# A change to a kernel

A Trainium2 kernel in raw Bass. Each change is traced through the code before it is run; then its result is given, and at the end why.

## The inputs

From the reference program:

~~~python
D_MODEL = 1024
BATCH = 1
SEQ = 256
DEPTH = 1
DEC_BATCH = 8
DEC_SEQ = 4
PAST_LEN = 1024
PAGE_SIZE = 128
MIX_W = D_MODEL
POOL_W = MIX_W // 2
POOL_WINDOWS = (2, 4, 8, 16)
N_POOL_GROUPS = 4
POOL_GW = POOL_W // N_POOL_GROUPS
POOL_STATE = 15
ATT_W = MIX_W - POOL_W
HEAD_DIM = 128
N_HEADS = ATT_W // HEAD_DIM
IDX_HEADS = 8
IDX_DIM = 64
TOPK_MAX = 256
ROPE_THETA = 10000.0
Q_BLOCK = 128
N_KEYS = 128
N_EXPERTS = N_KEYS * N_KEYS
PEER_HEADS = 8
PEER_TOPK = 16
PEER_QDIM = 256
PEER_HALF = PEER_QDIM // 2
PEER_BLOCK = 128
EPS = 1e-6
SPLIT_SIZES = (POOL_W, N_HEADS * HEAD_DIM, HEAD_DIM, HEAD_DIM, IDX_HEADS * IDX_DIM, IDX_DIM, IDX_HEADS)
IN_W = POOL_W + N_HEADS * HEAD_DIM + 2 * HEAD_DIM + IDX_HEADS * IDX_DIM + IDX_DIM + IDX_HEADS
kernel_name = "hybrid_pool_dsa_peer_step"
_drawn_inputs = setup_inputs
def setup_inputs(seed: int = 0) -> dict:
    key = jax.random.key(seed)
    ks = jax.random.split(key, 24)
    f32 = jnp.float32
    n_pages = PAST_LEN // PAGE_SIZE
    n_used = DEC_BATCH * n_pages
    n_pool = (n_used * 5 + 3) // 4
    nrm = lambda k, shape, s: jax.random.normal(k, shape, f32) * s
    perm = jax.random.permutation(ks[0], n_pool)[:n_used]
    return {
        "x_prompt": nrm(ks[1], (BATCH, SEQ, D_MODEL), 1.0),
        "x_sample": nrm(ks[2], (DEC_BATCH, DEC_SEQ, D_MODEL), 1.0),
        "cache_k": nrm(ks[3], (DEPTH, n_pool, PAGE_SIZE, HEAD_DIM), 1.0),
        "cache_v": nrm(ks[4], (DEPTH, n_pool, PAGE_SIZE, HEAD_DIM), 1.0),
        "cache_ik": nrm(ks[5], (DEPTH, n_pool, PAGE_SIZE, IDX_DIM), 1.0),
        "state_pool": nrm(ks[6], (DEPTH, DEC_BATCH, POOL_STATE, POOL_W), 1.0),
        "page_table": perm.reshape(DEC_BATCH, n_pages).astype(jnp.int32),
        "norm1_g": 1.0 + nrm(ks[7], (DEPTH, D_MODEL), 0.02),
        "w_in": nrm(ks[8], (DEPTH, D_MODEL, IN_W), D_MODEL ** -0.5),
        "q_norm_g": 1.0 + nrm(ks[9], (DEPTH, HEAD_DIM), 0.02),
        "k_norm_g": 1.0 + nrm(ks[10], (DEPTH, HEAD_DIM), 0.02),
        "w_pool": nrm(ks[11], (DEPTH, N_POOL_GROUPS, POOL_GW, POOL_GW), POOL_GW ** -0.5),
        "pool_scale": 1.0 + nrm(ks[12], (DEPTH, POOL_W), 0.1),
        "w_o": nrm(ks[13], (DEPTH, MIX_W, D_MODEL), MIX_W ** -0.5),
        "norm2_g": 1.0 + nrm(ks[14], (DEPTH, D_MODEL), 0.02),
        "w_pq": nrm(ks[15], (DEPTH, D_MODEL, PEER_HEADS * PEER_QDIM), D_MODEL ** -0.5),
        "sub_keys": nrm(ks[16], (DEPTH, PEER_HEADS, 2, N_KEYS, PEER_HALF), PEER_HALF ** -0.5),
        "expert_u": nrm(ks[17], (DEPTH, N_EXPERTS, D_MODEL), D_MODEL ** -0.5),
        "expert_v": nrm(ks[18], (DEPTH, N_EXPERTS, D_MODEL), 0.35),
    }
def setup_inputs(seed=0):
    import zlib
    import numpy as np
    out = dict(_drawn_inputs(seed))
    spreads = {}
    factors = {'q_norm_g': 5.968, 'norm2_g': 2.8}
    for name, (base, spread) in spreads.items():
        noise = np.random.default_rng([zlib.crc32(name.encode()), seed]).standard_normal(out[name].shape)
        drawn = base * np.exp(spread * noise) if base else spread * noise
        out[name] = __import__('jax').numpy.asarray(drawn.astype(out[name].dtype))
    for name, factor in factors.items():
        out[name] = (out[name] * factor).astype(out[name].dtype)
    return out
~~~

## The kernel

This version passes the check below. Parts that the changes do not touch are left out, as marked.

~~~python
from contextlib import ExitStack
import numpy as np
import concourse.bass as bass
from concourse import mybir
ALU = mybir.AluOpType
ACT = mybir.ActivationFunctionType
AX = mybir.AxisListType.X
F32 = mybir.dt.float32
F32R = mybir.dt.float32r
BF16 = mybir.dt.bfloat16
I32 = mybir.dt.int32
U32 = mybir.dt.uint32
P = 128
# ... lines 14 to 19 left out
def shape_constants(SEQ, DB, DS, PAST, NH, HD, IH, ID, NST):
# ... lines 21 to 33 left out
    for g, w in enumerate(WINDOWS):
        for t in range(SEQ):
            lo = max(0, t + 1 - w)
            band[lo:t + 1, g, t] = 1.0 / min(t + 1, w)
# ... lines 38 to 50 left out
    for g in range(DB // 4):
        for j in range(4):
            for h in range(IH):
                for s in range(DS):
                    row = 32 * j + h * DS + s
                    fold[(4 * g + j) * DS + s, g, row] = 1.0
                    own[row, g, 4 * g + j] = 1.0
# ... lines 58 to 60 left out
class Named(dict):
    def __init__(self, nc, ctx):
        self.nc, self.ctx = nc, ctx
    def __missing__(self, name):
        self[name] = self.ctx.enter_context(self.nc.semaphore(name))
        return self[name]
def hybrid_kernel(nc, x_t, cache_kt, cache_v, cache_ikt, state_pool, page_table, gain_cols, head_gains,
# ... lines 68 to 72 left out
    SEQ = k_prompt.shape[2]
    DS = k_sample.shape[2]
    D = x_t.shape[0] * x_t.shape[1]
# ... lines 76 to 81 left out
    NH = (D - PW) // HD
    NK = keys_t.shape[2]
    RH = keys_t.shape[1] // 2
# ... lines 85 to 87 left out
    TK = 16
    KC = D // P
    NS = DB * DS
# ... lines 91 to 96 left out
    RSLOTS = 2 * RH
# ... lines 98 to 102 left out
    assert max(WINDOWS) <= 16 and 4 * ZQ == IN_W and O_Q <= 2 * ZQ <= O_IQ and PW <= 2 * ZQ
    assert SEQ == 2 * P and NS == 32 and D == 8 * P and PAGE == P and HD == P and NK == P and NG == 4
    assert DS == 4 and DB == 8 and IH == 8 and ID == 64 and NH == 4 and RH == 8 and NPG == 8
    ctx = ExitStack()
    psum = ctx.enter_context(nc.psum_tensor("psum", [P, 8, BANK], F32))
# ... lines 108 to 110 left out
    def at(name, off, shape, dt=F32):
        n = int(np.prod(shape[1:])) * (2 if dt == BF16 else 4)
        assert off * 4 + n <= WORDS * 4, (name, off, n, WORDS)
        high[0] = max(high[0], off * 4 + n)
        return nc.alloc_sbuf_tensor_at(name, shape, dt, offset=base + off * 4)
    cur = [0]
    def take(name, shape, dt=F32):
        n = (int(np.prod(shape[1:])) * (2 if dt == BF16 else 4) + 31) // 32 * 8
        t = at(name, cur[0], shape, dt)
        cur[0] += n
        return t
# ... lines 122 to 124 left out
    NU = NK
# ... lines 126 to 131 left out
    dots = take("dots", [P, NS])
    a_s = take("a_s", [P, NS])
    F0 = cur[0]
    kT = take("kT", [P, DB, PAST])
    ikT = at("ikT", F0, [ID, DB, PAST])
    w_o_sb = at("w_o_sb", F0, [P, 8, 2, 4, P])
# ... lines 138 to 141 left out
    v_cache = at("v_cache", W0, [P, DB, NPG, HD])
    cur[0] = W0
# ... lines 144 to 157 left out
    assert cur[0] <= W0 + DB * NPG * HD <= W0 + 3 * KC * ZQ
    cur[0] = W0 + DB * NPG * HD
    SLICES = 4
    EARLY = 1
    assert cur[0] + (EARLY + 1) * KC * P <= W0 + 3 * KC * ZQ
    diag1 = at("diag1", cur[0] + EARLY * KC * P, [P, IH, P])
    w_slice = take("w_slice", [P, SLICES, KC, P])
    rwork = at("rwork", cur[0], [P, 2, 4, NK])
    probT_s = at("probT_s", cur[0], [P, NPG, P])
    prob_p = take("prob_p", [P, NH, SEQ])
    sr_s = at("sr_s", cur[0], [P, 4, NK])
    h_rows = at("h_rows", cur[0], [NS, D])
# ... lines 170 to 172 left out
    assert cur[0] <= Z0
    cur[0] = Z0
# ... lines 175 to 177 left out
    iqT = at("iqT", A1, [P, IH // 2, SEQ])
    ikT_p = at("ikT_p", A1 + IH // 2 * SEQ, [P, SEQ])
    sq2 = at("sq2", A1, [P, KC, NT])
# ... lines 181 to 184 left out
    assert cur[0] <= F0 + NK * NT
    cur[0] = F0 + NK * NT
    hT = at("hT", cur[0], [P, KC, NT])
    catT = take("catT", [P, KC, NT])
    sq = at("sq", cur[0], [P, KC, NT])
    log_s = at("log_s", cur[0], [P, 2, KEYS])
    rel_s = take("rel_s", [P, 2, KEYS])
    bias_s = at("bias_s", cur[0], [NS, KEYS], BF16)
# ... lines 193 to 196 left out
    assert cur[0] <= F0 + NK * NT + 8 * D
    cur[0] = F0 + NK * NT + 8 * D
    q_s = take("q_s", [P, DB, 8, DS])
    iq_s = take("iq_s", [64, DB, IH, DS])
    q_ring = at("q_ring", cur[0], [P, 2, SEQ])
# ... lines 202 to 208 left out
    pnew = take("pnew", [P, 2, NS])
    assert cur[0] <= F0 + NK * NT + 10 * D
    cur[0] = F0 + NK * NT + 10 * D
    rope_tmp = take("rope_tmp", [P, 4, (NH + 1) * HD // 2])
    head_sq = take("head_sq", [P, NH + 1, HD])
    idx_tmp = take("idx_tmp", [P, 4, (IH + 1) * ID // 2])
    gain5 = take("gain5", [P, NH + 1, HD])
    rope = take("rope", [P, 3, HD + ID])
    iota = take("iota", [P, P])
    assert cur[0] <= F0 + NK * NT + 10 * D + 2 * KC * NT
    cur[0] = F0 + NK * NT + 10 * D + 2 * KC * NT
    pages = take("pages", [1, DB * NPG], I32)
    iw = take("iw", [P, 3, IH])
    own = take("own", [P, 2, DB])
    causal_new = take("causal_new", [NS, DS])
    ones = take("ones", [P, P])
    sr = at("sr", Z0, [P, 2, RSLOTS, NK])
    T0 = F0 + 10496
    cur[0] = T0
    hit = take("hit", [P, RH * TK, TK], BF16)
    picked = take("picked", [P, RH * TK, TK])
    cand = take("cand", [P, 2, 2, TK, TK])
    slots = take("slots", [P, 3, 3, RH, TK])
    assert cur[0] <= W0 + DB * NPG * HD
    cur[0] = Z0 + 2 * RSLOTS * NK
    sv = take("sv", [P, 3, RSLOTS, TK])
    fv = take("fv", [P, 3, RH, TK])
    q_rows = take("q_rows", [P, 2, P])
    assert cur[0] <= Z0 + 3 * IN_W
    cur[0] = D0
    si = take("si", [P, 3, RSLOTS, TK], U32)
    fi = take("fi", [P, 3, RH, TK], U32)
    q_tr = take("q_tr", [P, 2, P])
    assert cur[0] <= F0 + NK * NT
# ... lines 243 to 248 stand in the diff
    w_lo = take("w_lo", [P, RING, KC, P], F32R)
    w_hi = take("w_hi", [P, RING, KC, P], F32R)
    NB = 4
    ag_hi = at("ag_hi", cur[0], [P, RING, SEQ], F32R)
    ag_lo = at("ag_lo", cur[0] + RING * SEQ, [P, 2, SEQ], F32R)
    j_hot = take("j_hot", [P, 2, NB, P])
    i_hot = take("i_hot", [P, 2, NB, NU])
    H0 = cur[0]
    h_hi = take("h_hi", [P, KC, SEQ], F32R)
    h_lo = take("h_lo", [P, KC, SEQ], F32R)
    cur[0] = H0
    x_res = take("x_res", [P, KC, NT])
    a_diag = take("a_diag", [P, NS, NS])
    eye = take("eye", [P, NS, NS], BF16)
    y_rows = take("y_rows", [P, 2, P])
    assert cur[0] <= H0 + 2 * KC * SEQ
    iota_ps = psum[:, 0, 0:P]
    fab_ps = psum[:, 0, P:P + 2 * RH * TK].rearrange("p (c n) -> p c n", c=2)
    top_ps = psum[:, 0, 3 * P:3 * P + 3 * RH].rearrange("p (t h) -> p t h", t=3)
    sum_ps = psum[:, 0, 3 * P + 3 * RH:3 * P + 6 * RH].rearrange("p (t h) -> p t h", t=3)
    sib_ps = psum[:, 1, 0:RSLOTS * TK].rearrange("p (r a) -> p r a", a=TK)
    fab_int = psum[:, 1, RSLOTS * TK:RSLOTS * TK + 2 * RH * TK].bitcast(U32).rearrange("p (c n) -> p c n", c=2)
    eq_ps = psum[:, 1, :].rearrange("p (b i) -> p b i", b=NB)
    x1_save = nc.dram_tensor("x1_save", [P, KC, NT], F32, kind="Internal").ap()
    h_save = nc.dram_tensor("h_save", [NS, D], F32, kind="Internal").ap()
# ... lines 274 to 280 stand in the diff
        shape = list(a.shape)
        shape[axis] = n
        return a.to_broadcast(shape)
    FRONT = 16
    SPAN = (P, SEQ)
    W_IK = (24, 24, 16)
    K_SP = 44
    K_POOL = DB * NPG - K_SP
# ... lines 289 to 307 stand in the diff
    early_loads = [
        (rope[0:NS, 2, :], c_rope[SEQ:NT, :]), (rope[:, 0:2, :], c_rope[0:SEQ, :].rearrange("(t p) c -> p t c", p=P)),
        (fold[:], c_fold), (causal_new[:], c_causal_new), (own[:], c_own), (iota[:], c_iota),
        (gain5[:], head_gains),
    ]
    late_loads = [
        (band0[:], c_band[0:P, :, 0:REACH]), (band1[:], c_band[P:SEQ, :, P:SEQ]), (band_state[:], c_band_state),
        (band_new[:], c_band_new), (w_pool_sb[:], w_pool[0].rearrange("g c n -> c g n")),
        (state_sb[:], state_pool[0].rearrange("b r d -> (b r) d")),
        (causal[:], c_causal.rearrange("(t p) c -> p t c", p=P)),
    ]
    ORDER = (2, 0, 1)
    def page_loads(eng, first, cache, dst, width, sem, pages_n):
        with eng.Fori(0, pages_n // 4) as i:
            pg = [eng.value_load(pages[0:1, bass.ds(4 * i + (first + u), 1)], min_val=0, max_val=NPOOL - 1)
                  for u in range(4)]
            for u in range(4):
                eng.dma_start(dst[:, bass.ds((4 * i + (first + u)) * width, width)],
                              cache[0, bass.ds(pg[u], 1), :, :].rearrange("a p d -> (a p) d")).then_inc(sem, 16)
    def ik_loads(eng, first, n, sem="ik_in"):
# ... lines 328 to 333 stand in the diff
        act.wait_ge(S["rs_psum"], 4 * q4 + 4)
        for t in range(2):
            a = copy(sr[:, t, 4 * q4:4 * q4 + 4, :].rearrange("p a b -> p (a b)"), psum[:, 4 + t, :])
        a.then_inc(S["rs_copied"], 1)
    with nc.Block() as block:
        @block.sync
        def _(sp):
            for k in range(0, KC, 2):
                sp.dma_start(xT[:, k:k + 2, :], x_t[:, k:k + 2, :]).then_inc(S[f"x_in{k // 2}"], 16)
            sp.dma_start(ident[:], c_ident).then_inc(S["ident_in"], 16)
            for k in range(KC):
                sp.dma_start(w_most[:, k], w_in_blocks[k, :, 0:3, :]).then_inc(S[f"w_in_in{k}"], 16)
                sp.dma_start(w_rest[:, k], w_in_blocks[k, :, 3, :]).then_inc(S[f"w_in_in{k}"], 16)
            sp.wait_ge(S["gains_in"], 16 * len(gain_loads))
# ... lines 348 to 351 left out
            def load_slice(q):
# ... lines 353 to 355 left out
                elif old >= Q_PQ:
                    sp.wait_ge(S["rq_psum"], old - Q_PQ + 1)
                elif old >= 4:
                    sp.wait_ge(S["wo_psum"], 2 * (old - 4) + 2)
                elif old >= 0:
# ... lines 361 to 363 left out
            def k_loads(first, n):
                page_loads(sp, first, cache_kt, kT[:].rearrange("p b k -> p (b k)"), PAGE, S["k_in"], n)
# ... lines 366 to 393 left out
                    sp.dma_start(dst, z[0:n, t, col:col + w]).then_inc(S["rows_out"], 16)
            sp.dma_start(pool_prompt[0, 0], z[P - NST:P, 1, 0:PW]).then_inc(S["rows_out"], 16)
            for b in range(DB):
                sp.dma_start(pool_sample[0, b, NST - DS:NST, :], z[b * DS:(b + 1) * DS, 2, 0:PW]
                             ).then_inc(S["rows_out"], 16)
            for q in range(12, 14):
                load_slice(q)
            sp.wait_ge(S["log_g_done"], 2)
            for i in range(4):
                load_slice(14 + i)
                for q in (2 * i, 2 * i + 1):
                    sp.dma_start(w_o_sb[:, q].rearrange("p a k j -> p (a k) j"), w_o_half[q]).then_inc(S["w_o_in"], 16)
            for q in range(18, Q_SAMPLE):
                load_slice(q)
# ... lines 408 to 416 stand in the diff
            for q in range(Q_SAMPLE, Q_SAMPLE + SLICES):
                load_slice(q)
            for n in range(FRONT):
                sp.wait_ge(S["prod_done"], n + 1)
                load_u(n + RING, n % RING)
                if n % 3 == 1 and n < 9:
                    q = Q_SAMPLE + SLICES * (n // 3 + 1)
                    for i in range(SLICES):
                        load_slice(q + i)
                if n == 8:
                    sp.wait_ge(S["rows_copied"], 2)
                    sp.dma_start(h_save, h_rows[:]).then_inc(S["h_saved"], 16)
                if n == 11:
                    sp.dma_start(x1_save, xT[:]).then_inc(S["x1_saved"], 16)
            with sp.Fori(FRONT // RING + 1, G_AT // RING) as m:
                for s in range(RING):
                    sp.wait_ge(S["prod_done"], RING * m + (s - RING + 1))
                    load_u(RING * m + s, s)
            def load_h(u):
                if u == 0:
                    sp.wait_ge(S["eidx_ready"], 1)
                if u >= 2:
# ... lines 439 to 453 stand in the diff
            for c in range(0, KC, 2):
                sp.wait_ge(S["y_added"], c + 3)
                sp.dma_start(y_t[:, c:c + 2, 0:SEQ], x_res[:, c:c + 2, 0:SEQ]).then_inc(S["out_done"], 16)
            sp.wait_ge(S["out_done"], 16 * (2 + KC // 2))
        @block.tensor
        def _(pe):
            def tr(out, in_):
                n = in_.shape[0]
                return pe.transpose(out, in_, ident[0:n, 0:n])
            pe.wait_ge(S["ones_set"], 1)
            for c in range(KC):
                pe.wait_ge(S["sq_ready"], c + 1)
                mm = pe.matmul(psum[:, 4, 0:NT], ones[:, :], sq[:, c, :], start=(c == 0), stop=(c == KC - 1))
            mm.then_inc(S["ssq_done"], 1)
# ... lines 468 to 473 left out
            def z_prompt(i, first=0, last=KC):
                if i >= 4 and first == 0:
                    pe.wait_ge(S["zp_copied"], i - 3)
                for k in range(first, last):
# ... lines 478 to 493 left out
            def scores_s(g, q, keys, new, banks):
                for lo, w, bank in ((0, BANK, banks[0]), (BANK, BANK, banks[1]), (PAST, DS, banks[2])):
                    for j in range(4):
                        k = new(4 * g + j) if lo == PAST else keys(4 * g + j)[:, lo:lo + w]
# ... lines 498 to 531 left out
            for lo, w, bank in ((0, BANK, 0), (BANK, BANK, 1), (PAST, DS, 2)):
                for g in range(2):
                    mm = pe.matmul(psum[0:NS, bank, 0:w], w_fold[:, g, :], rel_s[:, g, lo:lo + w],
# ... lines 535 to 666 left out
            def rq(r, first=0, last=KC):
                if first == 0:
# ... lines 669 to 673 left out
                for k in range(first, last):
# ... lines 675 to 692 left out
            def sample_spread(g):
# ... lines 694 to 696 left out
                for lo, w, bank in ((0, BANK, 2), (BANK, BANK, 3), (PAST, DS, 6 + g)):
                    mm = pe.matmul(psum[:, bank, 0:w], fold16[:, g, :], bias_s[:, lo:lo + w], start=True, stop=True)
# ... lines 699 to 802 left out
            def low_in(n):
                if n < LO_FROM:
                    pe.wait_ge(S["w_lo_ready"], n + 1)
                else:
                    pe.wait_ge(S["w_lo_dve"], n - LO_FROM + 1)
            def prod_u(s, n, free=True, late=False):
                pe.wait_ge(S["w_hi_ready"], n + 1)
                if late:
                    low_in(n)
                else:
                    pe.wait_ge(S["w_lo_ready"], n + 1)
# ... lines 814 to 816 left out
                for c in range(KC):
                    for a, b in ((w_hi, h_hi), (w_hi, h_lo), (w_lo, h_hi)):
# ... lines 819 to 821 left out
                mm.then_inc(S["prod_done"], 1)
# ... lines 823 to 843 left out
            with pe.Fori(FRONT // RING, SLOTS_AT // RING) as m:
                for s in range(RING):
                    prod_u(s, RING * m + s)
            for t in range(3):
                pe.wait_ge(S["slots_ready"], t + 1)
                m = P if t < 2 else 2 * TK
                for a in range(3):
                    mm = tr(psum[0:m, SLOT_BANKS[t], a * P:(a + 1) * P],
                            slots[:, t, a].rearrange("p h k -> p (h k)")[:, 0:m])
                mm.then_inc(S["slots_psum"], 1)
            with pe.Fori(SLOTS_AT // RING, G_AT // RING) as m:
                for s in range(RING):
                    prod_u(s, RING * m + s)
            pe.wait_ge(S["slots_copied"], 3)
            for s in range(RING):
                prod_u(s, G_AT + s)
                spread(s, s, s >= 2)
            with pe.Fori(G_AT // RING + 1, G_END // RING) as m:
                for s in range(RING):
                    prod_u(s, RING * m + s)
                    spread(s, RING * m + (s - G_AT))
            for n in range(G_END, NU):
# ... lines 866 to 871 stand in the diff
                pe.wait_ge(S["ag_lo_ready"], v + 1)
                if first:
                    pe.wait_ge(S["g_done"], G_STEPS)
                for c in range(KC):
# ... lines 876 to 883 stand in the diff
                        mm.then_inc(S["y_psum"], 1)
                if not last:
                    mm.then_inc(S["prod_done"], 1)
# ... lines 887 to 896 stand in the diff
                for u in range(NS):
                    if ROW_AT[u] == NU + v:
                        expert_rows(u)
                if v == NU - 3:
                    pe.wait_ge(S["rows_copied"], 3)
                    for a in range(2):
                        mm = tr(psum[:, 3, a * P:(a + 1) * P], y_rows[:, a, :])
                    mm.then_inc(S["rows_turned"], 1)
                prod_v(v, first=(v == 0), last=(v == NU - 1))
        @block.scalar
        def _(act):
            def copy(out, in_):
                return act.activation(out, in_, ACT.Copy)
            for c in range(KC):
# ... lines 911 to 986 left out
            def copy_pT(t):
# ... lines 988 to 990 left out
                lo = 1 - t
                copy(probT[:, NH * lo:2 * NH, :].rearrange("p a b -> p (a b)"),
                     psum[:, 2 + lo:4, :].rearrange("p a b -> p (a b)")).then_inc(S["pT_copied"], 1)
# ... lines 994 to 1017 left out
            def split_w(s, q, n, free=True):
                act.wait_ge(w_in_ring[s], 16 * q)
                if free:
                    act.wait_ge(S["prod_done"], n - 3)
                copy(w_hi[:, s], w_raw[:, s]).then_inc(S["w_hi_ready"], 1)
# ... lines 1023 to 1063 left out
            for g in range(2):
                act.wait_ge(S["ysT_psum"], g + 1)
                c0 = SEQ + g * 4 * DS
                copy(catT[:, NG:NG + NH, c0:c0 + 4 * DS].rearrange("p h (j s) -> p h j s", j=4),
                     psum[:, 2 + g, 0:P].rearrange("p (j h s) -> p h j s", j=4, s=DS)[:, 0:NH]
                     ).then_inc(S["ys_copied"], 1)
            act.wait_ge(S["wo_s_psum"], 1)
            copy(wo_rows[:].rearrange("p a b -> p (a b)"), psum[:, 6, 0:2 * P]).then_inc(S["wo_rows_copied"], 1)
            act.wait_ge(S["x1_ready"], 1)
            act.activation(sq2[:, :, SEQ:NT], xT[:, :, SEQ:NT], ACT.Square).then_inc(S["sq2_ready"], 1)
            copy_q(14)
            split_w(0, 1, 0, False)
            act.wait_ge(S["rstd_half"], 3)
            act.activation(rstd_a[:, SEQ:NT], rstd_b[:, SEQ:NT], ACT.Sqrt).then_inc(S["rstd_root"], 1)
            copy_q(15)
# ... lines 1079 to 1084 stand in the diff
                n = RING * m + s
                act.wait_ge(S["prod_done"], n + 1)
# ... lines 1087 to 1100 stand in the diff
                    i = n // 3
                    act.wait_ge(S["rq_s_psum"], i + 1)
                    if i >= 2:
                        act.wait_ge(S["q_tr_psum"], i - 1)
                    copy(q_rows[:, i % 2, :], psum[:, 6, 0:P]).then_inc(S["rq_s_copied"], 1)
                if n < 12 and n % 3 == 2:
                    i = n // 3
                    act.wait_ge(S["q_tr_psum"], i + 1)
                    if i >= 2:
                        act.wait_ge(S["rs_s_psum"], i - 1)
                    copy(q_tr[:, i % 2, :], psum[:, 7, 0:P]).then_inc(S["q_tr_copied"], 1)
                if n in (3, 6):
                    half = n // 3 - 1
                    act.wait_ge(S["rows_turned"], half + 1)
                    copy(h_rows[:, 4 * P * half:4 * P * (half + 1)], psum[0:NS, 1, :]).then_inc(S["rows_copied"], 1)
# ... lines 1116 to 1119 left out
            with act.Fori(FRONT // RING, EXP_AT // RING) as m:
# ... lines 1121 to 1123 left out
            for t in range(3):
                H = RH if t < 2 else 2
                a = act.activation(slots[:, t, 2, 0:H], slots[:, t, 2, 0:H], ACT.Exp)
            a.then_inc(S["rexp_out"], 1)
            act.activation(small[:, 63:64], gains[:, 0:1], ACT.Gelu)
            with act.Fori(EXP_AT // RING, SLOTS_AT // RING) as m:
                for s in range(RING):
                    ahead(m, s)
            for t in range(3):
                act.wait_ge(S["slots_psum"], t + 1)
                if t < 2:
                    for i, dst in enumerate((iT, jT, wT)):
                        a = copy(dst[:, t * P:(t + 1) * P], psum[:, SLOT_BANKS[t], i * P:(i + 1) * P])
                else:
                    for j in range(4):
                        for i, dst in enumerate((iT, jT, wT)):
                            a = copy(dst[32 * j:32 * j + 32, SEQ:NT],
                                     psum[0:32, SLOT_BANKS[t], i * P + 32 * j:i * P + 32 * j + 32])
                a.then_inc(S["slots_copied"], 1)
            with act.Fori(SLOTS_AT // RING, G_AT // RING) as m:
                for s in range(RING):
# ... lines 1145 to 1150 stand in the diff
            def high_ag(s, v, free=True):
                if free:
                    act.wait_ge(S["prod_done"], v + (NU - 3))
# ... lines 1154 to 1160 stand in the diff
            act.wait_ge(S["act_free"], NU)
            for v in range(NU):
# ... lines 1163 to 1172 stand in the diff
        @block.gpsimd
        def _(pool):
            steps = [0]
            def settle(ins):
                steps[0] += 1
                ins.then_inc(S["pool_step"], 1)
                pool.wait_ge(S["pool_step"], steps[0])
            pool.memset(ones[:, :], 1.0).then_inc(S["ones_set"], 1)
            for dst, src in gain_loads:
                pool.dma_start(dst, src).then_inc(S["gains_in"], 16)
            for dst, src in early_loads:
                pool.dma_start(dst, src).then_inc(S["consts_in"], 16)
            pool.wait_ge(S["gains_in"], 16 * len(gain_loads))
            ik_loads(pool, W_IK[0], W_IK[1], "ik_in_pool")
            pool.wait_ge(S["consts_in"], 16 * len(early_loads))
            for i, t in enumerate(ORDER):
# ... lines 1189 to 1203 left out
                pool.tensor_tensor(x[:, :, 0], tmp[0], tmp[1], ALU.subtract)
# ... lines 1205 to 1214 left out
            def k_loads(first, n):
                page_loads(pool, first, cache_kt, kT[:].rearrange("p b k -> p (b k)"), PAGE, S["k_in_pool"], n)
# ... lines 1217 to 1225 left out
            def v_loads(first, n):
                page_loads(pool, first, cache_v, v_cache[:].rearrange("p b n d -> p (b n d)"), HD, S["v_in"], n)
# ... lines 1228 to 1233 left out
            pool.tensor_tensor(h_lo[:], h2[:, :, 0:SEQ], h_hi[:].bitcast(F32), ALU.subtract).then_inc(S["h_lo_p"], 1)
            def low_w(s, n):
                pool.wait_ge(S["w_hi_ready"], n + 1)
                pool.tensor_tensor(w_lo[:, s], w_raw[:, s], w_hi[:, s].bitcast(F32), ALU.subtract
                                   ).then_inc(S["w_lo_ready"], 1)
            for n in range(RING):
                low_w(n, n)
            with pool.Fori(1, G_AT // RING) as m:
                for s in range(RING):
                    low_w(s, RING * m + s)
            u_table = expert_u.rearrange("a n d -> (a n) d")
            v_table = expert_v.rearrange("a n d -> (a n) d")
            def fetch_u(u):
                if u == 0:
                    pool.wait_ge(S["eidx_ready"], 1)
                if u >= 2:
                    pool.wait_ge(S["dots_done"], u - 1)
                pool.indirect_dma_start(rows_in[:, u % 2, :], None, u_table,
# ... lines 1252 to 1272 stand in the diff
        def _(dve):
            steps = [0]
            def settle(ins):
                steps[0] += 1
                ins.then_inc(S["dve_step"], 1)
                dve.wait_ge(S["dve_step"], steps[0])
            def inverse_mean(out, in_, n, half):
                settle(dve.tensor_scalar(out, in_, 1.0 / n, EPS, ALU.mult, ALU.add))
                dve.reciprocal(out, out).then_inc(half, 1)
            dve.wait_ge(S["ssq_done"], 1)
            inverse_mean(rstd_b[:, :], psum[:, 4, 0:NT], D, S["rstd_half"])
            dve.wait_ge(S["consts_in"], 16 * len(early_loads))
            dve.tensor_copy(iota16[:, :], iota[:, :]).then_inc(S["iota16_ready"], 1)
            dve.wait_ge(S["rstd_root"], 1)
# ... lines 1287 to 1290 left out
            def rope_qk(i):
# ... lines 1292 to 1312 left out
                dve.tensor_tensor(x[:, :, 0], tmp[0], tmp[1], ALU.subtract)
# ... lines 1314 to 1363 left out
            def norm2_p(_):
                dve.wait_ge(S["ssq_done"], 2)
                inverse_mean(rstd_b[:, 0:SEQ], psum[:, 0, 0:SEQ], D, S["rstd_half"])
# ... lines 1367 to 1405 left out
            inverse_mean(rstd_b[:, SEQ:NT], psum[:, 2, 0:NS], D, S["rstd_half"])
# ... lines 1407 to 1425 left out
            def route(tiles, h0, blocks):
                four, two = range(2 * h0, 2 * h0 + 4), (h0, h0 + 1)
                slot = {t: i for i, t in enumerate(tiles)}
                best16(tiles, {t: [sv[:, t, r] for r in four] for t in tiles},
                       {t: [si[:, t, r] for r in four] for t in tiles},
                       {t: [rwork[:, slot[t], i] for i in range(4)] for t in tiles}, blocks)
                for t in tiles:
                    for i, h in enumerate(two):
                        ins = dve.tensor_tensor(cand[:, slot[t], i], bc(sv[:, t, 2 * h], 2, TK),
                                                bc(sv[:, t, 2 * h + 1], 1, TK), ALU.add)
# ... lines 1436 to 1438 left out
                best16(tiles, {t: [fv[:, t, h] for h in two] for t in tiles},
                       {t: [fi[:, t, h] for h in two] for t in tiles},
                       {t: [left[:, slot[t], i] for i in range(2)] for t in tiles},
                       {t: [sums[:, slot[t], i] for i in range(2)] for t in tiles})
# ... lines 1443 to 1451 left out
            for t in range(3):
                H = RH if t < 2 else 2
                dve.tensor_tensor(slots[:, t, 2, 0:H], fv[:, t, 0:H], bc(top_ps[:, t, 0:H], 2, TK), ALU.subtract
                                  ).then_inc(S["rexp_in"], 1)
            def look_up(t, c):
                H = RH if t < 2 else 2
                n = H * TK
                settle(dve.tensor_tensor(hit[:, 0:n, :], bc(iota16[:, 0:TK], 1, n), bc(fab_ps[:, c, 0:n], 2, TK),
                                         ALU.is_equal))
                ranks_of = sib_ps[:, 0:2 * H, :].rearrange("p (h c) a -> p c h a", c=2)
                settle(dve.tensor_tensor(picked[:, 0:n, :].rearrange("p (h k) a -> p h k a", k=TK),
                                         hit[:, 0:n, :].rearrange("p (h k) a -> p h k a", k=TK),
                                         bc(ranks_of[:, c], 2, TK), ALU.mult))
                settle(dve.tensor_reduce(slots[:, t, c].rearrange("p h k -> p (h k)")[:, 0:n], picked[:, 0:n, :],
                                         AX, ALU.add))
            for t in range(3):
                H = RH if t < 2 else 2
                n = H * TK
# ... lines 1470 to 1472 left out
                settle(dve.tensor_scalar(fab_int[:, 1, 0:n], f, TK - 1, None, ALU.bitwise_and))
# ... lines 1474 to 1480 left out
                dve.tensor_tensor(slots[:, t, 2, 0:H], slots[:, t, 2, 0:H], bc(sum_ps[:, t, 0:H], 2, TK), ALU.mult
# ... lines 1482 to 1496 left out
                dve.tensor_tensor(i_hot[:, k % 2], eq_ps, bc(wT[:, token], 2, NU), ALU.mult
                                  ).then_inc(S["hot_ready"], 1)
            def gate(s, n, steps, done=SEQ):
                dve.wait_ge(S["act_ready"], n - (G_AT - 1))
                dve.wait_ge(S["g_done"], steps)
                row = store[:, bass.ds(n, 1)].rearrange("p a t -> p (a t)")[:, 0:done]
                dve.tensor_tensor(row, psum[:, 2 + s, 0:done], row, ALU.mult).then_inc(S["act_free"], 1)
            def weigh(k):
                n = G_AT + k
                dve.wait_ge(S["g_psum"], k + 1)
                if k == 0:
                    dve.wait_ge(S["act_free"], n)
                g = psum[:, 6 + k % 2, :].rearrange("p (b i) -> p i b", i=NU)
                part = store[:, :, NB * k:NB * (k + 1)]
# ... lines 1511 to 1525 stand in the diff
                    dve.wait_ge(S["prod_done"], v + (NU - 1))
                dve.tensor_tensor(ag_lo[:, v % 2, :], store[:, v, :], ag_hi[:, v % RING, :].bitcast(F32), ALU.subtract
                                  ).then_inc(S["ag_lo_ready"], 1)
            hots(0)
            for k in range(G_STEPS):
                n = G_AT + k
                if k + 1 < G_STEPS:
# ... lines 1533 to 1549 stand in the diff
                if v + 2 < NU:
                    low_w(NU + v + 2)
# ... lines 1552 to 1559 stand in the diff
                    dve.tensor_tensor(a_diag[:], eye[:], bc(a_s[:, :], 2, NS), ALU.mult
                                      ).then_inc(S["diag_a_ready"], 1)
                if v == NU - 1:
                    dve.wait_ge(S["x_res_in"], 16)
                    dve.wait_ge(S["rows_turned"], 3)
                    x_s = x_res[:, :, SEQ:NT].rearrange("p (j a) t -> p a j t", a=2)
                    dve.tensor_tensor(x_s, x_s, psum[:, 3, 0:2 * P].rearrange("p (a j t) -> p a j t", a=2, t=NS),
                                      ALU.add).then_inc(S["y_added"], 1)
            for c in range(KC):
                dve.wait_ge(S["y_psum"], (2, 2, 4, 4, 5, 6, 7, 8)[c])
                dve.tensor_tensor(x_res[:, c, 0:SEQ], x_res[:, c, 0:SEQ], y_bank(c), ALU.add
                                  ).then_inc(S["y_added"], 1)
    ctx.close()
_INS = ["cache_v", "state_pool", "page_table", "w_pool", "expert_u", "expert_v"]
def kernel(**inputs):
# ... lines 1575 to 1578 left out
    SEQ, D = inputs["x_prompt"].shape[1:]
    DB, DS, _ = inputs["x_sample"].shape
# ... lines 1581 to 1583 left out
    NH = (D - PW) // HD
    IH = (inputs["w_in"].shape[2] - PW - NH * HD - 2 * HD - ID) // (ID + 1)
    PAST = a["page_table"].shape[1] * PAGE
    KC = D // P
# ... lines 1588 to 1591 left out
    x = np.concatenate([inputs["x_prompt"].reshape(SEQ, D), inputs["x_sample"].reshape(DB * DS, D)])
# ... lines 1593 to 1608 left out
    a.update(shape_constants(SEQ, DB, DS, PAST, (D - PW) // HD, HD, IH, ID, NST))
    outs = [("y_t", (P, D // P, SEQ + DB * DS)),
# ... lines 1611 to 1618 left out
    y = np.ascontiguousarray(r.results[0]["y_t"].transpose(2, 1, 0)).reshape(SEQ + DB * DS, D)
    return (y[:SEQ].reshape(1, SEQ, D), y[SEQ:].reshape(DB, DS, D)) + tuple(r.results[0][n] for n, _ in outs[1:])
~~~

## The check

Each version is built for the chip and then run in the instruction-level simulator with its race detector on. The run must end, and the outputs must be finite and agree with the reference within bounds. A version can fail by a data race, a semaphore race, a deadlock, NaN or inf, wrong values, a read of memory that it has not written, or a refusal by the build. The simulator fills memory that was never written with NaN and refuses most reads of bytes that still belong to an earlier tile.

## Change 1, to the kernel above

~~~diff
--- before.py
+++ after.py
@@ -243,6 +243,8 @@
     cur[0] = F0
     RING = 4
     store = take("store", [P, NU, SEQ])
+    raw_more = at("raw_more", cur[0] + 2 * D, [P, 2, KC, P])
+    lo_more = at("lo_more", cur[0] + 2 * D, [P, 2, KC, P], F32R)
     rows_in = take("rows_in", [P, 4, D])
     assert cur[0] == F0 + NK * NT
     w_raw = at("w_raw", cur[0], [P, RING, KC, P])
@@ -274,7 +276,8 @@
     S = Named(nc, ctx)
     w_slice_in = [ctx.enter_context(nc.semaphore(f"w_slice_in{i}")) for i in range(SLICES)]
     h_wide_in = [ctx.enter_context(nc.semaphore(f"h_wide_in{i}")) for i in range(2)]
-    row_in = [ctx.enter_context(nc.semaphore(f"row_in{i}")) for i in range(4)]
+    row_in = [ctx.enter_context(nc.semaphore(f"row_in{i}")) for i in range(2)]
+    v_more_in = [ctx.enter_context(nc.semaphore(f"v_more_in{i}")) for i in range(2)]
     w_in_ring = [ctx.enter_context(nc.semaphore(f"w_in_ring{i}")) for i in range(RING)]
     def bc(ap, axis, n):
         a = ap.unsqueeze(axis)
@@ -289,19 +292,18 @@
     UNITS = ((0, 2), (0, 3), (0, 1), (1, 2), (1, 3), (1, 1), (0, 0), (1, 0))
     CHUNKS = (0, 2, 4, 6, 1, 3, 5, 7)
     V_FIRST = 3 * NPG
-    EXP_AT = 28
+    EXP_AT = 32
     SLOT_BANKS = (7, 6, 1)
-    SLOTS_AT = 36
-    G_AT = 44
+    SLOTS_AT = 44
+    G_AT = 48
     G_STEPS = SEQ // NB
     G_END = G_AT + G_STEPS
     LAST = 2 * NU
     LO_FROM = G_END + RING
-    DOT_AT = tuple(G_AT + 4 + 6 * u if u < 10 else G_END + 2 + 4 * (u - 10) for u in range(NS))
-    GELU_AT = DOT_AT[-1] + 3
-    DIAG_AT = GELU_AT + 2
-    ROW_AT = tuple(DIAG_AT + 3 + 3 * (u // 2) for u in range(NS))
-    assert DOT_AT[9] < G_END and ROW_AT[-1] < LAST - 5
+    DOT_AT = tuple(G_AT + 1 + 2 * u for u in range(NS))
+    DIAG_AT = NU + 3
+    ROW_AT = tuple(NU + 6 + 15 * (u // 2) // 2 for u in range(NS))
+    assert DOT_AT[-1] < G_END and ROW_AT[-1] < LAST - 5
     assert G_AT % RING == 0 and G_END % RING == 0 and G_END <= NU - RING
     v_rows = expert_v.rearrange("a (n p) d -> (a n) p d", p=P)
     gain_loads = [(pages[0:1, :], page_table.rearrange("b n -> (b n)").unsqueeze(0)), (gains[:, :], gain_cols)]
@@ -328,6 +330,19 @@
         page_loads(eng, first, cache_ikt, ikT[:].rearrange("p b k -> p (b k)"), PAGE, S[sem], n)
     def weighed(k):
         return min(NB * (k + 1), SEQ)
+    V_RING = RING + 2
+    def v_raw(v):
+        r = v % V_RING
+        return w_raw[:, r] if r < RING else raw_more[:, r - RING]
+    def v_low(v):
+        r = v % V_RING
+        return w_lo[:, r] if r < RING else lo_more[:, r - RING]
+    def v_landed(eng, v):
+        r = v % V_RING
+        if r < RING:
+            eng.wait_ge(w_in_ring[r], 16 * (NU // RING + v // V_RING + 1))
+        else:
+            eng.wait_ge(v_more_in[r - RING], 16 * (v // V_RING + 1))
     def y_bank(c):
         return psum[:, (6, 6, 7, 7, 0, 1, 4, 5)[c], (c % 2 if c < 4 else 0) * SEQ:(c % 2 + 1 if c < 4 else 1) * SEQ]
     def rs_copy(act, copy, q4):
@@ -408,9 +423,16 @@
             def load_u(row, slot):
                 sp.dma_start(w_raw[:, slot], expert_ut[bass.ds(row, 1)].rearrange("a p c j -> p (a c) j")
                              ).then_inc(w_in_ring[slot], 16)
-            def load_v(row, slot):
-                sp.dma_start(w_raw[:, slot].rearrange("p c j -> p (c j)"),
-                             v_rows[bass.ds(row, 1)].rearrange("a p d -> (a p) d")).then_inc(w_in_ring[slot], 16)
+            def load_v(v):
+                r = v % V_RING
+                if v >= V_RING:
+                    sp.wait_ge(S["prod_done"], NU + v - V_RING + 1)
+                elif r < RING:
+                    sp.wait_ge(S["prod_done"], NU - RING + v + 1)
+                else:
+                    sp.wait_ge(S["dots_done"], NS)
+                sp.dma_start(v_raw(v).rearrange("p c j -> p (c j)"), v_rows[v]
+                             ).then_inc(w_in_ring[r] if r < RING else v_more_in[r - RING], 16)
             sp.wait_ge(S["wo_s_psum"], 1)
             for s in range(RING):
                 load_u(s, s)
@@ -439,15 +461,14 @@
                     sp.wait_ge(S["dots_done"], u - 1)
                 sp.dma_start(rows_in[:, 2 + u % 2, :], h_save[u:u + 1, :].to_broadcast([P, D])
                              ).then_inc(h_wide_in[u % 2], 16)
-            for n in range(G_AT, LAST):
+            for n in range(G_AT, NU):
                 sp.wait_ge(S["prod_done"], n - RING + 1)
-                if n < NU:
-                    load_u(n, n % RING)
-                else:
-                    load_v(n - NU, n % RING)
+                load_u(n, n % RING)
                 if n in DOT_AT:
                     load_h(DOT_AT.index(n))
-                if n == NU + 2 * RING:
+            for v in range(NU):
+                load_v(v)
+                if v == 2 * V_RING:
                     sp.dma_start(x_res[:], x1_save).then_inc(S["x_res_in"], 16)
             sp.wait_ge(S["y_added"], 1)
             sp.dma_start(y_t[:, :, SEQ:NT], x_res[:, :, SEQ:NT]).then_inc(S["out_done"], 16)
@@ -866,6 +887,7 @@
                 prod_u(n % RING, n, late=True)
             def prod_v(v, first=False, last=False):
                 s = v % RING
+                hi, lo, a_hi, a_lo = w_hi[:, s], v_low(v), ag_hi[:, s, :], ag_lo[:, v % 2, :]
                 pe.wait_ge(S["w_hi_ready"], NU + v + 1)
                 low_in(NU + v)
                 pe.wait_ge(S["ag_hi_ready"], v + 1)
@@ -876,8 +898,8 @@
                     if first and c >= 6:
                         pe.wait_ge(S["act_free"], NU + (c - 7))
                     i = 0
-                    for a, b in ((w_hi, ag_hi[:, s, :]), (w_hi, ag_lo[:, s % 2, :]), (w_lo, ag_hi[:, s, :])):
-                        mm = pe.matmul(y_bank(c), a[:, s, c, :], b, start=(first and i == 0 and c not in (1, 3)),
+                    for a, b in ((hi, a_hi), (hi, a_lo), (lo, a_hi)):
+                        mm = pe.matmul(y_bank(c), a[:, c, :], b, start=(first and i == 0 and c not in (1, 3)),
                                        stop=(last and i == 2), skip_group_check=True)
                         i += 1
                     if last:
@@ -887,10 +909,10 @@
             def expert_rows(u):
                 if u == 0:
                     pe.wait_ge(S["diag_a_ready"], 1)
-                pe.wait_ge(row_in[u % 4], 16 * ((NS // 2 if u % 4 < 2 else 0) + u // 4 + 1))
+                pe.wait_ge(row_in[u % 2], 16 * (NS // 2 + u // 2 + 1))
                 for j in range(4):
                     mm = pe.matmul(psum[32 * j:32 * j + 32, 2, 0:2 * P], a_diag[:, u, :],
-                                   rows_in[:, u % 4, j * 2 * P:(j + 1) * 2 * P], start=(u == 0), stop=(u == NS - 1),
+                                   rows_in[:, u % 2, j * 2 * P:(j + 1) * 2 * P], start=(u == 0), stop=(u == NS - 1),
                                    tile_position=(0, 32 * j), skip_group_check=True)
                 mm.then_inc(S["rows_done"], 1)
             for v in range(NU):
@@ -1079,6 +1101,10 @@
             split_w(1, 1, 1, False)
             rs_copy(act, copy, 3)
             split_w(2, 1, 2, False)
+            def split_v(v):
+                v_landed(act, v)
+                act.wait_ge(S["prod_done"], NU + v - 3)
+                copy(w_hi[:, v % RING], v_raw(v)).then_inc(S["w_hi_ready"], 1)
             def next_w(s, m, n, free=True):
                 split_w((s + 3) % RING, m + (1 if s == 0 else 2), n + 3, free)
             def ahead(m, s, free=True):
@@ -1087,14 +1113,17 @@
                 act.activation(store[:, bass.ds(n, 1)].rearrange("p a t -> p (a t)"), psum[:, 2 + s, 0:SEQ], ACT.Gelu
                                ).then_inc(S["act_free"], 1)
                 next_w(s, m, n, free)
-            def gated(m, s, done=SEQ):
+            def gated(m, s, done=SEQ, ends=False):
                 n = RING * m + s
                 act.wait_ge(S["prod_done"], n + 1)
                 a = act.activation(psum[:, 2 + s, 0:done], psum[:, 2 + s, 0:done], ACT.Gelu)
                 if done < SEQ:
                     a = act.activation(store[:, n, done:SEQ], psum[:, 2 + s, done:SEQ], ACT.Gelu)
                 a.then_inc(S["act_ready"], 1)
-                next_w(s, m, n)
+                if ends and s >= 1:
+                    split_v(s - 1)
+                else:
+                    next_w(s, m, n)
             for n in range(FRONT):
                 ahead(n // RING, n % RING, n > 0)
                 if n < 12 and n % 3 == 1:
@@ -1145,6 +1174,8 @@
                     ahead(m, s)
             for k in range(G_STEPS):
                 gated((G_AT + k) // RING, k % RING, weighed(k))
+            act.wait_ge(S["dots_done"], NS)
+            act.activation(a_s[:, :], dots[:, :], ACT.Gelu).then_inc(S["a_s_ready"], 1)
             with act.Fori(G_END // RING, NU // RING - 1) as m:
                 for s in range(RING):
                     gated(m, s)
@@ -1154,7 +1185,7 @@
                 copy(ag_hi[:, s, :], store[:, bass.ds(v, 1)].rearrange("p a t -> p (a t)")
                      ).then_inc(S["ag_hi_ready"], 1)
             for s in range(RING):
-                gated(NU // RING - 1, s)
+                gated(NU // RING - 1, s, ends=True)
                 if s >= 2:
                     act.wait_ge(S["g_done"], G_STEPS)
                     high_ag(s - 2, s - 2, False)
@@ -1163,10 +1194,7 @@
                 if v + 2 < NU:
                     high_ag((v + 2) % RING, v + 2, v >= 2)
                 if v + 3 < NU:
-                    next_w(v % RING, (NU + v) // RING, NU + v)
-                if NU + v == GELU_AT:
-                    act.wait_ge(S["dots_done"], NS)
-                    act.activation(a_s[:, :], dots[:, :], ACT.Gelu).then_inc(S["a_s_ready"], 1)
+                    split_v(v + 3)
                 if NU + v == ROW_AT[-1] + 1:
                     act.wait_ge(S["rows_done"], NS)
                     copy(y_rows[:].rearrange("p a b -> p (a b)"), psum[:, 2, 0:2 * P]).then_inc(S["rows_copied"], 1)
@@ -1252,21 +1280,17 @@
                                         bass.IndirectOffsetOnAxis(ap=eidx[:, u:u + 1], axis=0)
                                         ).then_inc(row_in[u % 2], 16)
             def fetch_v(u):
-                if u < 4:
+                if u < 2:
                     pool.wait_ge(S["dots_done"], NS)
                 else:
-                    pool.wait_ge(S["rows_done"], u - 3)
-                pool.indirect_dma_start(rows_in[:, u % 4, :], None, v_table,
+                    pool.wait_ge(S["rows_done"], u - u % 2)
+                pool.indirect_dma_start(rows_in[:, u % 2, :], None, v_table,
                                         bass.IndirectOffsetOnAxis(ap=eidx[:, u:u + 1], axis=0)
-                                        ).then_inc(row_in[u % 4], 16)
+                                        ).then_inc(row_in[u % 2], 16)
             for n in range(G_AT, LO_FROM):
                 low_w(n % RING, n)
-                for u in range(NS):
-                    if DOT_AT[u] == n + 4:
-                        fetch_u(u)
-            for u in range(NS):
-                if DOT_AT[u] >= LO_FROM + 4:
-                    fetch_u(u)
+                if n + 1 in DOT_AT:
+                    fetch_u(DOT_AT.index(n + 1))
             for u in range(NS):
                 fetch_v(u)
         @block.vector
@@ -1511,15 +1535,16 @@
                 dve.tensor_copy(part[:, n:NU], g[:, n:NU])
                 dve.tensor_tensor(part[:, 0:n], g[:, 0:n], part[:, 0:n], ALU.mult).then_inc(S["g_done"], 1)
             def dot(u):
+                dve.wait_ge(S["w_lo_ready"], DOT_AT[u] + 3)
                 dve.wait_ge(row_in[u % 2], 16 * (u // 2 + 1))
                 dve.wait_ge(h_wide_in[u % 2], 16 * (u // 2 + 1))
                 dve.scalar_tensor_tensor(rows_in[:, u % 2, :], rows_in[:, u % 2, :], 1.0, rows_in[:, 2 + u % 2, :],
                                          ALU.mult, ALU.mult, accum_out=dots[:, u:u + 1]).then_inc(S["dots_done"], 1)
             def low_w(n):
                 s = n % RING
+                lo, raw = (w_lo[:, s], w_raw[:, s]) if n < NU else (v_low(n - NU), v_raw(n - NU))
                 dve.wait_ge(S["w_hi_ready"], n + 1)
-                dve.tensor_tensor(w_lo[:, s], w_raw[:, s], w_hi[:, s].bitcast(F32), ALU.subtract
-                                  ).then_inc(S["w_lo_dve"], 1)
+                dve.tensor_tensor(lo, raw, w_hi[:, s].bitcast(F32), ALU.subtract).then_inc(S["w_lo_dve"], 1)
             def low_ag(v, free=True):
                 dve.wait_ge(S["ag_hi_ready"], v + 1)
                 if free:
@@ -1533,17 +1558,15 @@
                     hots(k + 1)
                 if k:
                     gate((n - 1) % RING, n - 1, k, weighed(k - 1))
-                weigh(k)
                 if n in DOT_AT:
                     dot(DOT_AT.index(n))
+                weigh(k)
             for n in range(G_END - 1, NU):
                 gate(n % RING, n, G_STEPS)
+                if n >= NU - 2:
+                    low_ag(n - (NU - 2), False)
                 if n + 3 >= LO_FROM:
                     low_w(n + 3)
-                if n >= G_END and n in DOT_AT:
-                    dot(DOT_AT.index(n))
-                if n >= NU - 2:
-                    low_ag(n - (NU - 2), False)
             low_w(NU + 3)
             for v in range(2, NU):
                 low_ag(v)
@@ -1552,8 +1575,6 @@
                 if v == 2:
                     settle(dve.tensor_tensor(eye[:], bc(iota16[:, 0:NS], 1, NS), bc(iota16[:, 0:NS], 2, NS),
                                              ALU.is_equal))
-                if NU + v in DOT_AT:
-                    dot(DOT_AT.index(NU + v))
                 if NU + v == DIAG_AT:
                     dve.wait_ge(S["a_s_ready"], 1)
                     settle(dve.tensor_tensor(a_s[:, :], a_s[:, :], wT[:, SEQ:NT], ALU.mult))
~~~

### Trace

1. Hunks in order.
- SBUF: `raw_more` and `lo_more`, both at `cur[0] + 2 * D` after `store`.
- Semaphores: `row_in` shrinks from 4 to 2; `v_more_in` has 2.
- Constants: `EXP_AT` 28→32, `SLOTS_AT` 36→44, `G_AT` 44→48, `DOT_AT`, `DIAG_AT` and `ROW_AT`; `GELU_AT` is removed.
- Helpers: `v_raw`, `v_low`, `v_landed`, with `V_RING` = 6.
- SP: `load_v` takes its own waits, and the load loop is split at NU.
- PE: `prod_v` reads `v_low(v)`; `expert_rows` uses two row slots.
- ACT: `split_v`, `gated(..., ends)`, and the `a_s` Gelu moved after the G steps.
- Pool: `fetch_u` and `fetch_v` are rescheduled over two slots.
- DVE: `dot` gains a `w_lo_ready` wait and precedes `weigh`; `low_w` takes the six-slot buffers; `low_ag` is moved before `low_w`.

2. New space. `store` has 128·256 = 32768 words and `rows_in` 4·1024 = 4096, so the end is F0+36864 = F0+NK·NT, as asserted. `raw_more` starts 2048 words after `store`, on `rows_in[:, 2:4]`, and holds 2·8·128 = 2048 words. It fits exactly. `lo_more` shares its bytes, so for r = 4, 5 the DVE subtraction is in place. ACT's `w_hi` copy reads raw first, and DVE waits for `w_hi_ready`. This closes.

3. Do the V loads overwrite live data? v = 0 waits for `prod_done` 125, so unit 124 in slot 0 is finished. v = 4 waits for `dots_done` 32, after the last read of the h rows. v = 6 waits for `prod_done` 129, so product v = 0 is finished. A late trip, v = 127 (r = 1), waits for 250, which covers v = 121. No live slot is overwritten.

4. V-load counts. Slot 0 receives 32 U loads, and v = 0 is its 33rd: `v_landed` waits for 16·33. v = 6 waits for 16·34. v = 4 waits on `v_more_in[0]` for 16, v = 10 for 32. A second load on one semaphore is issued only after the product that consumed the first, so increments of two DMAs do not mix.

5. `w_hi` keeps four slots. `split_v(v)` waits for `prod_done` NU+v-3, which finishes product NU+v-4. `w_lo` slot r for v = 0..3 last held unit NU-4+v, covered by the same count through `w_hi_ready`. Later reuse is six products apart. This closes.

6. Could the dots deadlock? Dot 0 stands at DVE n = 49 and waits for `w_lo_ready` 52, hence `low_w(51)`. That needs ACT's split inside `gated(48)`, which needs product 48. `gate(48)` precedes the dot on DVE. Pool issues fetch 2 at n = 52, after `low_w(51)`. In the middle, dot 15 (n = 79) waits for 82, and `fetch_u(17)` comes at n = 82, after `low_w(81)`. The last, dot 31 at n = 111, waits for 114, and Pool reaches 116. SP issues `load_u(51)` before `load_h(1)`. ACT's wait for `dots_done` 32 follows `gated(111)`, while dot 31 needs only the split from `gated(110)`. No cycle.

7. Rows of expert V. `fetch_v(2)` and `fetch_v(3)` wait for `rows_done` 2, so their slots are free. `expert_rows(0)` waits for 16·17 on `row_in[0]`, after 16 U fetches. `ROW_AT[-1]` = 128+6+112 = 246 < 251.

8. The moved constants affect bytes under `store`, which starts at F0. `T0 = F0 + 10496` is unchanged, and 10496 = 41·256, so T0 is the start of `store` row 41. `hit` is `[P, 128, 16]` BF16, 4096 bytes or 1024 words: exactly rows 41 to 44. `picked` (2048 words), `cand` (1024) and then `slots` from row 57 follow. Which unit writes row 41, and after what?

9. ACT order: after Exp and `rexp_out` comes `with act.Fori(EXP_AT // RING, SLOTS_AT // RING)`, now m = 8..10, units 32..43. Only then comes `act.wait_ge(S["slots_psum"], t + 1)`. `ahead` writes `store[:, bass.ds(n, 1)]` after `prod_done` n+1. So rows 41, 42 and 43 are written before ACT has waited for the slots. Before the change this loop ended at unit 35, below row 41, and later rows followed the waits for `slots_psum`.

10. Does another engine hold unit 41 back until the look-ups finish? PE's loop `pe.Fori(FRONT // RING, SLOTS_AT // RING)` now runs through unit 43 before `pe.wait_ge(S["slots_ready"], t + 1)`. `prod_u` prints waits on `w_hi_ready` and `w_lo_ready`; its next three lines are left out. Pool's `low_w` waits only for `w_hi_ready`, SP's loop only for `prod_done`, and `split_w` for the ring load and `prod_done`. No printed wait in this chain depends on DVE's look-up progress.

11. On DVE, `look_up` writes `hit` and then reads it to form `picked`, for both c and all three t, in program order after the `rexp_in` increments. Those increments release ACT into Exp and units 32..43. Thus ACT's write of row 41 and DVE's writes and reads of `hit` run on different engines with no semaphore between them. The Trainium skill's overview says engines run in parallel and synchronise only through semaphores, and calls unsynchronised access to the same memory a hazard. `settle` orders only DVE against itself.

12. Rows 44 and up: ACT has passed `slots_psum` 3, which follows `slots_ready` 3 and all look-ups. Row 44 is safe, so the overlap is rows 41 to 43.

13. Remaining places. `DIAG_AT` = 131 waits for `a_s_ready`, given long before. `x_res` is loaded after `load_v(12)`, which waits for `prod_done` 135, past every `h_hi` read. Both close.

14. Ranking: the one open fault is ACT's Gelu into `store` rows 41..43 against DVE's `hit`. It lacks ordering on every schedule; damaged activations or ranks would be its consequence. The forecast is that the race detector reports it first.

Verdict before the run: it fails with a data race (chance of passing: 5 in 100).

### Result

The version failed with a data race.

~~~text
RaceCondition: Single-core race (core 0)
WRITE(store_140) without proper synchronization with prior op READ(hit_130) which is DVE instruction #520, but this WRITE is only synchronized with DVE instructions through #498.
Prior Instruction I-11110 : DVE TensorTensor wait:S[dve_step]>=196 out=[dt.float32@picked_131_set:[[2048, 128], [1, 2048]]] in=[dt.bfloat16@hit_130_set:[[2048, 128], [1, 2048]], dt.float32@psum_set+528:[[4096, 128], [32, 8], [0, 16], [1, 16]]] op=AluOpType.mult  update:S[dve_step]++1
Current Instruction I-8247 : ACT Activation out=[dt.float32@store_140_set:R[Activation_tmp_8245][[32768, 128], [1, 256]]] in=[dt.float32@psum_set+1536:[[4096, 128], [1, 256]], 0, 1, 0] func=ActivationFunctionType.Gelu  update:S[act_free]++1
~~~

## Trying a fix

Steps 8 to 11 found this: the current ACT Gelu writing `store_140` is the `ahead` write into rows 41 to 43, and the prior DVE #520 is `look_up` reading `hit_130` for `picked_131`, while ACT is synchronised with DVE only through #498. `SLOTS_AT` 36→44 set it off.

~~~diff
--- before.py
+++ after.py
@@ -295,5 +295,5 @@
     EXP_AT = 32
     SLOT_BANKS = (7, 6, 1)
-    SLOTS_AT = 44
+    SLOTS_AT = 40
     G_AT = 48
     G_STEPS = SEQ // NB
~~~

ACT now stops at unit 39, word 10240 of `store`, below `hit` at 10496, before its `slots_psum` waits; rows 41 to 43 follow all look-ups. PE makes the same split, and 32, 40 and 48 divide by `RING`. No semaphore total changes, and `EXP_AT` and `G_AT` keep their new values. The remaining risk is a hidden fault in the dot or six-slot V schedule, or in a left-out line; both schedules recount cleanly. Chance of passing: 87 in 100.

The patched version passed the check.

The run confirms that ending the loop at unit 39 removes the race, and that no other fault shows in the simulator; the patched version was not run on a chip. The patch cures the fault. It gives up half of the move of `SLOTS_AT` (36 to 40, not 44), so ACT takes units 40 to 43 after its `slots_psum` waits. Scratch starting at row 44 would be another place to mend; taken in the same order, it would have to end at or below `W0 + DB * NPG * HD`, as the assert after `slots` asks; the line that sets `W0` is left out, so this cannot be checked here.

## Why change 1 failed

The deciding rule is the Trainium skill's overview: engines run in parallel, and unsynchronised access to the same memory is a real hazard. Before the change the `EXP_AT` loop ended at unit 35, and the `slots_psum` waits came before row 36, so every write of the rows under `hit` followed the look-ups. A chip is exposed too: either engine can overwrite the other's live values. Not run there.

The trace in hindsight. The forecast was right. Steps 8 to 11 decided it: the row arithmetic, the units 32 to 43, and the missing order against `look_up`.

The recount agrees with step 8: `picked` takes rows 45 to 52, `cand` rows 53 to 56, and `slots` begins at row 57.

Step 11's "release ACT into Exp" rests on a wait that is left out. Steps 10 and 12 lean on partly printed code: three lines of `prod_u`, and the `slots_ready` increments.

The pass of the patched version settles, in the simulator, the doubts closed in steps 2 to 7 and 13, because the ring, row and dot code is the same there.

To carry over. When a loop bound such as `SLOTS_AT` moves later in a kernel whose scratch aliases a growing buffer, recompute which rows that loop writes before its wait and compare them with the scratch's fixed start, here `T0`.
